# A change to a kernel

A Trainium2 kernel in raw Bass. Each change is traced through the code before it is run; then its result is given, and at the end why.

## The inputs

From the reference program:

~~~python
D_MODEL = 1024
BATCH = 1
SEQ = 256
DEPTH = 2
CHUNK = 64
Q_BLOCK = 128
D_FF = 2816
C_CONV = 512
CONV_WIDTH = 31
N_HEADS = 8
NOPE_DIM = 64
ROPE_DIM = 32
QK_DIM = NOPE_DIM + ROPE_DIM
V_DIM = 64
Q_LORA = 256
KV_LORA = 256
ROPE_THETA = 10000.0
EPS = 1e-6
D_IN = 2 * C_CONV + Q_LORA + KV_LORA + ROPE_DIM + 2 * D_MODEL
kernel_name = 'hybrid_conformer_mla_gated'
_drawn_inputs = setup_inputs
def setup_inputs(seed: int = 0) -> dict:
    key = jax.random.key(seed)
    ks = jax.random.split(key, 32)
    def nrm(k, shape, fan_in):
        return jax.random.normal(k, shape, jnp.float32) * fan_in ** -0.5
    def gain(k, shape):
        return 1.0 + 0.05 * jax.random.normal(k, shape, jnp.float32)
    def small(k, shape, s):
        return s * jax.random.normal(k, shape, jnp.float32)
    x = jax.random.normal(ks[0], (BATCH, SEQ, D_MODEL), jnp.float32)
    offset = jax.random.randint(ks[1], (BATCH, 1), 0, 1024, dtype=jnp.int32)
    positions = offset + jnp.arange(SEQ, dtype=jnp.int32)[None, :]
    return {
        'x': x,
        'positions': positions,
        'ffn1_norm': gain(ks[2], (DEPTH, D_MODEL)),
        'ffn1_w_gate': nrm(ks[3], (DEPTH, D_MODEL, D_FF), D_MODEL),
        'ffn1_w_up': nrm(ks[4], (DEPTH, D_MODEL, D_FF), D_MODEL),
        'ffn1_w_down': nrm(ks[5], (DEPTH, D_FF, D_MODEL), D_FF),
        'mix_norm': gain(ks[6], (DEPTH, D_MODEL)),
        'w_in': nrm(ks[7], (DEPTH, D_MODEL, D_IN), D_MODEL),
        'gate_bias': small(ks[8], (DEPTH, 2, D_MODEL), 0.1),
        'conv_w': nrm(ks[9], (DEPTH, CONV_WIDTH, C_CONV), CONV_WIDTH),
        'conv_b': small(ks[10], (DEPTH, C_CONV), 0.02),
        'conv_ln_g': gain(ks[11], (DEPTH, C_CONV)),
        'conv_ln_b': small(ks[12], (DEPTH, C_CONV), 0.02),
        'w_conv_out': nrm(ks[13], (DEPTH, C_CONV, D_MODEL), C_CONV),
        'cq_norm': gain(ks[14], (DEPTH, Q_LORA)),
        'ckv_norm': gain(ks[15], (DEPTH, KV_LORA)),
        'w_uq': nrm(ks[16], (DEPTH, Q_LORA, N_HEADS * QK_DIM), Q_LORA),
        'w_ukv': nrm(ks[17], (DEPTH, KV_LORA, N_HEADS * (NOPE_DIM + V_DIM)), KV_LORA),
        'q_norm': gain(ks[18], (DEPTH, QK_DIM)),
        'k_norm': gain(ks[19], (DEPTH, QK_DIM)),
        'w_mla_out': nrm(ks[20], (DEPTH, N_HEADS * V_DIM, D_MODEL), N_HEADS * V_DIM),
        'w_out': nrm(ks[21], (DEPTH, D_MODEL, D_MODEL), D_MODEL),
        'ffn2_norm': gain(ks[22], (DEPTH, D_MODEL)),
        'ffn2_w_gate': nrm(ks[23], (DEPTH, D_MODEL, D_FF), D_MODEL),
        'ffn2_w_up': nrm(ks[24], (DEPTH, D_MODEL, D_FF), D_MODEL),
        'ffn2_w_down': nrm(ks[25], (DEPTH, D_FF, D_MODEL), D_FF),
    }
def setup_inputs(seed=0):
    import zlib
    import numpy as np
    out = dict(_drawn_inputs(seed))
    spreads = {}
    factors = {'gate_bias': 3.198,
     'conv_b': 2.993,
     'conv_ln_b': 6.404,
     'cq_norm': 8.0,
     'ckv_norm': 7.192,
     'q_norm': 8.0,
     'k_norm': 8.0}
    for name, (base, spread) in spreads.items():
        noise = np.random.default_rng([zlib.crc32(name.encode()), seed]).standard_normal(out[name].shape)
        drawn = base * np.exp(spread * noise) if base else spread * noise
        out[name] = __import__('jax').numpy.asarray(drawn.astype(out[name].dtype))
    for name, factor in factors.items():
        out[name] = (out[name] * factor).astype(out[name].dtype)
    return out
~~~

## The kernel

This version passes the check below. Parts that the changes do not touch are left out, as marked.

~~~python
from contextlib import ExitStack
import numpy as np
import concourse.bass as bass
from concourse import mybir
ALU = mybir.AluOpType
ACT = mybir.ActivationFunctionType
AX = mybir.AxisListType
F32 = mybir.dt.float32
F32R = mybir.dt.float32r
BF16 = mybir.dt.bfloat16
I32 = mybir.dt.int32
P = 128
DEPTH = 2
D = 1024
SEQ = 256
TT = SEQ // P
# ... lines 17 to 20 left out
C = 512
CT = C // P
W = 31
H = 8
NOPE, ROPE, VD = 64, 32, 64
QK = NOPE + ROPE
# ... lines 27 to 32 left out
EPS = 1e-6
SCALE = float(QK) ** -0.5
MASKED = -1e30
UNIT = 4 * PR
RAW = 3
RING = 6
LEAD = 5
U_FFN = 3 * NCH
U_MIX = 24
U_LAYER = 2 * U_FFN + U_MIX
# ... lines 43 to 53 stand in the diff
V_W = 0
V_CB = CT * W
V_LG = V_CB + CT
V_LB = V_LG + CT
# ... lines 58 to 60 left out
V_N = V_QK + 2
# ... lines 62 to 75 left out
def trunk(nc, a):
    with ExitStack() as ctx:
        def sb(name, shape, dt=F32):
            return ctx.enter_context(nc.sbuf_tensor(name, shape, dt))
        def sem(name):
            return ctx.enter_context(nc.semaphore(name))
        raw = sb("raw", [P, RAW, UNIT])
        whi = sb("whi", [P, RING, UNIT], F32R)
        wlo = sb("wlo", [P, RING, UNIT], F32R)
# ... lines 85 to 92 left out
        ktok = sb("ktok", [P, TT, H, QK])
        vtok = sb("vtok", [P, TT, H, VD])
        cu = sb("cu", [P, CT, W - 1 + SEQ])
        cacc = sb("cacc", [P, CT, SEQ])
        qkT = sb("qkT", [P, 2, 2 * SEQ])
        pT = sb("pT", [P, 2, 3 * P])
        bias = sb("bias", [P, C])
# ... lines 100 to 102 left out
        vec = sb("vec", [P, V_N])
# ... lines 104 to 107 left out
        small = sb("small", [P, 96 + TT * ROPE])
        expo = sb("expo", [P, 1])
        zero = sb("zero", [P, C], BF16)
        ss = small[:, 0:2]
        ms = small[:, 2:4]
        rs = small[:, 4:6]
        ss4 = small[:, 6:10]
        rs4 = small[:, 10:14]
# ... lines 116 to 124 stand in the diff
        gu = gates[:, 1, 0:TT * FC].rearrange("p (t f) -> p t f", t=TT)
        pr = gates[:, :, 2 * D - PR:2 * D]
        junk = gates[:, :, 0:H * QK]
        qtok = htok[:, 0:TT * H * QK].rearrange("p (t h d) -> p t h d", t=TT, h=H)
        otok = gain[:, :].rearrange("p (t n) -> p t n", t=TT)
# ... lines 130 to 132 left out
        prob = tail.rearrange("p (t k) -> p t k", t=TT)
        csq = cu[:, :, W - 1:W - 1 + SEQ]
        bank = ctx.enter_context(nc.psum_tensor("bank", [P, 8, 512], F32))
        raw_landed = [sem(f"raw_landed{i}") for i in range(RAW)]
        whi_ready = sem("whi_ready")
        wlo_ready = sem("wlo_ready")
# ... lines 139 to 165 left out
        pr_ready = sem("pr_ready")
        kr_ready = sem("kr_ready")
# ... lines 168 to 173 left out
        lat_lo = sem("lat_lo")
        tanh_ready = sem("tanh_ready")
        cu_ready = sem("cu_ready")
        q_done = sem("q_done")
        kv_done = sem("kv_done")
        q_ready = sem("q_ready")
# ... lines 180 to 182 left out
        qk_ms = sem("qk_ms")
        qk_rs = sem("qk_rs")
        qk_norm = sem("qk_norm")
        pool_step = sem("pool_step")
        gate_done = sem("gate_done")
        gate_sum = sem("gate_sum")
        gate_ready = sem("gate_ready")
        qkt_done = sem("qkt_done")
# ... lines 191 to 197 stand in the diff
        pt_ready = sem("pt_ready")
        pv_done = sem("pv_done")
        o_ready = sem("o_ready")
# ... lines 201 to 203 left out
        tap = sem("tap")
# ... lines 205 to 229 left out
        def unit_waits(eng, l, u):
            eng.wait_ge(wlo_ready, l * U_LAYER + u + (RAW + 1))
        def unit_released(eng, l, u):
            eng.wait_ge(unit_free, l * U_LAYER + u + (RING + 1))
# ... lines 234 to 237 left out
        def per_norm_half(l, n, t, h):
            return l * (6 * TT) + ((n * TT + t) * 2 + h + 1)
        def slot(u, n):
# ... lines 241 to 246 stand in the diff
            with eng.Fori(0, (NCH - 3) // 2) as i:
                pair(i * 2 + 1, 1)
                pair(i * 2 + 2, 2)
            last()
        @block.sync
        def _(sp):
            def place(l, u, u0, pairs):
                sp.wait_ge(wlo_ready, l * U_LAYER + u + 1)
                for dst, src in pairs:
                    sp.dma_start(dst, src).then_inc(raw_landed[slot(u0, RAW)], 16)
# ... lines 257 to 269 left out
            def load_gain(l, n):
                sp.wait_ge(h_ready, l * (3 * TT) + (n * TT + 1))
                sp.dma_start(gain[:, :], norms[n][bass.ds(l, 1), :].to_broadcast([P, D])).then_inc(gain_landed, 16)
# ... lines 273 to 293 left out
            with sp.Fori(0, DEPTH) as l:
# ... lines 295 to 297 left out
                sp.dma_start(vec[:, :], a["vec"][l]).then_inc(vec_landed, 16)
                for n, w in enumerate((a["q_norm"], a["k_norm"])):
                    sp.dma_start(qkg[:, n, :], w[bass.ds(l, 1), NOPE:QK].to_broadcast([P, ROPE])).then_inc(vec_landed, 16)
                for h in range(2):
                    block_of(l, UM + M_PR + h, a["w_in"], 4 * h * P, 4, O1, PR)
                def conv_units(base, j):
# ... lines 304 to 312 stand in the diff
                for h in range(2):
                    block_of(l, UM + M_MLA + h, a["w_mla_out"], 2 * h * P, 2, 0, D)
                for h in range(2):
                    block_of(l, UM + M_CO + h, a["w_conv_out"], 2 * h * P, 2, 0, D)
# ... lines 317 to 325 left out
        def _(pool):
# ... lines 327 to 332 left out
            def root(out, in_):
                return nc.gpsimd.tensor_tensor(out, in_, expo[:, :].to_broadcast([P, out.shape[-1]]), ALU.pow)
            def norm(l, n):
                for t in range(TT):
                    pool.wait_ge(ms_ready, per_norm(l, n, t))
                    root(rs[:, t:t + 1], ms[:, t:t + 1]).then_inc(rs_ready, 1)
            with pool.Fori(0, DEPTH) as l:
# ... lines 340 to 382 left out
                root(rs4, ss4).then_inc(pr_rs, 1)
                pool.wait_ge(vec_landed, (l + 1) * 48)
                pool.wait_ge(trig_ready, (l + 1) * 2)
                pool.wait_ge(pr_ready, (l + 1) * 2)
# ... lines 387 to 391 left out
                def seen():
# ... lines 393 to 409 left out
                for t in range(TT):
                    step(nc.gpsimd.tensor_tensor(qtok[:, t, :, NOPE:QK], qtok[:, t, :, NOPE:QK],
                                                 qkg[:, 0:1, :].to_broadcast([P, H, ROPE]), ALU.mult))
                seen()
                rotate(qtok[:, :, :, NOPE:NOPE + HALF], qtok[:, :, :, NOPE + HALF:QK],
# ... lines 415 to 424 stand in the diff
        @block.tensor
        def _(pe):
            def products(out, lhs, rhs, start, stop, skip=False):
                (lh, ll), (rh, rl) = lhs, rhs
                nc.tensor.matmul(out, lh, rh, start=start, stop=False, skip_group_check=skip)
                nc.tensor.matmul(out, lh, rl, start=False, stop=False, skip_group_check=skip)
                return nc.tensor.matmul(out, ll, rh, start=False, stop=stop, skip_group_check=skip)
# ... lines 432 to 437 left out
            def gT(k, t):
                return gThi[:, k, t * P:(t + 1) * P], gTlo[:, k, t * P:(t + 1) * P]
            def wt(u0, n, k, row, cols):
                return view(whi, u0, n, k)[:, row, cols], view(wlo, u0, n, k)[:, row, cols]
# ... lines 442 to 454 left out
            def ffn(l, f):
                n = 2 * f
                def gate_up(c, c0, t):
                    if not isinstance(c, int) or c > 0:
                        pe.wait_ge(gu_ready, per_ffn(l, f, c - 1, t))
                    for h in range(2):
                        if isinstance(c, int) and c == 0:
                            pe.wait_ge(nlo, per_norm_half(l, n, t, h))
                        if t == 0:
                            unit_waits(pe, l, unit_gu(f, c, h))
# ... lines 465 to 534 left out
            def conv_in(l, j, base, b0, between=None):
                for g in range(2):
                    u = UM + base + g
                    unit_waits(pe, l, u)
                    for ct in range(2):
                        if between and (g, ct) == (1, 0):
                            between(l)
                        for k in range(KD):
                            ins = products(bank[:, b0 + g, ct * SEQ:(ct + 1) * SEQ],
                                           wt(u, 2048, KD, k, slice(ct * P, (ct + 1) * P)), hT(k),
                                           start=(k == 0), stop=(k == KD - 1))
                    ins.then_inc(unit_free, 1)
            def head_turn(l, h):
                if h == 0:
                    pe.wait_ge(pool_step, (l + 1) * N_ROT)
                    pe.wait_ge(qk_norm, (l + 1) * 2)
                else:
                    pe.wait_ge(qkt_ready, l * (2 * H) + 2 * h)
                for j, tok in enumerate((qtok, ktok)):
                    for t in range(TT):
                        o = j * SEQ + t * P
                        ins = nc.tensor.transpose(bank[0:QK, 4, o:o + P], tok[:, t, h, :], ident[:, :])
# ... lines 557 to 564 stand in the diff
                                 stop=True).then_inc(s_done, 1)
            def head_probs(l, h):
                pe.wait_ge(exp_ready, l * H + h + 1)
                if h:
                    pe.wait_ge(pt_ready, l * H + h)
                nc.tensor.transpose(bank[:, 6, 0:P], prob[:, 0, 0:P], ident[:, :])
                nc.tensor.transpose(bank[:, 6, P:2 * P], prob[:, 1, 0:P], ident[:, :])
# ... lines 572 to 583 stand in the diff
                    if i in between:
                        between[i]()
                    if t == 0:
                        unit_waits(pe, l, u + i)
# ... lines 588 to 594 left out
                    elif i == units - 1:
                        ins.then_inc(done, 1)
            def mean(l):
                pe.wait_ge(tap, (l + 1) * N_TAP)
# ... lines 599 to 603 left out
            def mixer(l):
                for t in range(TT):
                    norm(l, 1, t)
                    for h in range(2):
                        u = UM + M_PR + h
                        if t == 0:
                            unit_waits(pe, l, u)
                        pe.wait_ge(nlo, per_norm_half(l, 1, t, h))
                        for k in range(4):
                            for m in range(2):
                                ins = products(bank[:, 2 * t + m, 0:PR // 2], hT(4 * h + k, t),
                                               wt(u, 4 * PR, 4, k, slice(m * PR // 2, (m + 1) * PR // 2)),
                                               start=(h == 0 and k == 0), stop=(h == 1 and k == 3))
                        if t == 1:
                            ins.then_inc(unit_free, 1)
# ... lines 619 to 635 stand in the diff
                    if t == 0:
                        unit_waits(pe, l, UM + M_UKV)
                        pe.wait_ge(lat_lo, l * 4 + 4)
# ... lines 639 to 667 stand in the diff
                                           start=(kh == 0 and k == 0), stop=(kh == 1 and k == 3))
                        if t == 1:
# ... lines 670 to 686 stand in the diff
                for t in range(TT):
                    if t == 0:
                        pe.wait_ge(o_ready, (l + 1) * H)
                    for k in range(4):
                        ins = nc.tensor.transpose(bank[:, 4 + t, k * P:(k + 1) * P], otok[:, t, k * P:(k + 1) * P],
# ... lines 692 to 725 left out
            pe.sem_inc(unit_free, RING)
# ... lines 727 to 734 left out
        def _(act):
            def split(l, u0, turns=0):
                n = (l * (U_LAYER // RAW) + turns + (u0 // RAW + 1)) * 32
                act.wait_ge(raw_landed[slot(u0, RAW)], n)
                act.wait_ge(unit_free, l * U_LAYER + turns * RAW + (u0 + 1))
                nc.scalar.activation(whi[:, slot(u0, RING), 0:USED[u0]], raw[:, slot(u0, RAW), 0:USED[u0]],
                                     ACT.Copy).then_inc(whi_ready, 1)
            def norm_squares(l, n, t):
# ... lines 743 to 745 left out
                nc.scalar.activation(htok[:, t * D:(t + 1) * D], x[:, t, :], ACT.Square,
                                     accum_out=ss[:, t:t + 1]).then_inc(sq_ready, 1)
# ... lines 748 to 802 left out
            def mixer(l):
                s = iter(range(UM + LEAD, UM + U_MIX + LEAD))
                def one():
                    split(l, next(s))
                def load_bias(g):
                    act.dma_start(bias[:, :], a["gate_bias"][l, g // 2:g // 2 + 1, (g % 2) * C:(g % 2 + 1) * C]
                                  .to_broadcast([P, C])).then_inc(bias_landed, 16)
# ... lines 810 to 813 left out
                for t in range(TT):
# ... lines 815 to 819 left out
                    nc.scalar.activation(pr[:, t, :].rearrange("p (m n) -> p m n", m=2),
                                         bank[:, 2 * t:2 * t + 2, 0:PR // 2], ACT.Copy).then_inc(pr_ready, 1)
                    act.wait_ge(pr_ready, l * 2 + t + 1)
                    for j in range(2):
                        nc.scalar.activation(junk[:, t, j * QL:(j + 1) * QL], pr[:, t, j * QL:(j + 1) * QL], ACT.Square,
                                             accum_out=ss4[:, 2 * t + j:2 * t + j + 1]).then_inc(pr_sq, 1)
                one()
                one()
                act.wait_ge(vec_landed, (l + 1) * 48)
                for j in range(2):
                    act.wait_ge(lat_tr, l * 2 + j + 1)
# ... lines 831 to 864 stand in the diff
                                             ACT.Copy).then_inc(kv_ready, 1)
                    act.wait_ge(pool_step, l * N_ROT + 7)
                    nc.scalar.activation(ktok[:, t, 1:H, NOPE:QK],
                                         ktok[:, t, 0:1, NOPE:QK].to_broadcast([P, H - 1, ROPE]),
                                         ACT.Copy).then_inc(kr_ready, 1)
                act.wait_ge(kv_ready, (l + 1) * 8)
                act.wait_ge(qk_sum, l * 2 + 1)
                squares = junk.rearrange("p t (h d) -> p t h d", h=H)
                for t in range(TT):
                    nc.scalar.activation(squares[:, t, :, NOPE:QK],
                                         krope[:, t:t + 1, :].to_broadcast([P, H, ROPE]), ACT.Square)
                nc.scalar.activation(squares[:, :, :, 0:NOPE], ktok[:, :, :, 0:NOPE],
# ... lines 877 to 882 stand in the diff
                        nc.scalar.activation(qkT[0:QK, h % 2, j * SEQ:(j + 1) * SEQ],
# ... lines 884 to 895 stand in the diff
                    nc.scalar.activation(pT[:, h % 2, :], bank[:, 6, 0:3 * P], ACT.Copy).then_inc(pt_ready, 1)
                def gate_tanh(g):
                    for t in range(TT):
                        act.wait_ge(gate_sum, l * 8 + (g * 2 + t + 1))
                        o = gates[:, t, g * C:(g + 1) * C]
                        nc.scalar.activation(o, o, ACT.Tanh, scale=0.5).then_inc(gate_ready, 1)
                    if g < 3:
                        load_bias(g + 1)
# ... lines 904 to 926 stand in the diff
                for t in range(TT):
                    act.wait_ge(ot_done, l * 2 + t + 1)
                    nc.scalar.activation(hThi[:, 0:4, t * P:(t + 1) * P],
                                         bank[:, 4 + t, :].rearrange("p (k n) -> p k n", k=4),
                                         ACT.Copy).then_inc(ot_hi, 1)
                gate_tanh(3)
                one()
                act.dma_start(gain[:, :], norms[2][bass.ds(l, 1), :].to_broadcast([P, D])).then_inc(gain_landed, 16)
                load_tables(ACT.Silu, 89)
                act.wait_ge(ln_ready, l + 1)
                for ct in range(CT):
                    nc.scalar.activation(cacc[:, ct, :], cacc[:, ct, :], ACT.Silu,
                                         scale=vec[:, V_LG + ct:V_LG + ct + 1],
                                         bias=vec[:, V_LB + ct:V_LB + ct + 1]).then_inc(act_silu, 1)
                act.wait_ge(act_silu, (l + 1) * CT)
                nc.scalar.activation(gThi[:, :, :], cacc[:, :, :], ACT.Copy).then_inc(c_hi, 1)
                one()
                one()
                for t in range(TT):
                    for h in range(2):
                        act.wait_ge(yt_done, l * 4 + t * 2 + h + 1)
                        nc.scalar.activation(hThi[:, 4 * h:4 * h + 4, t * P:(t + 1) * P],
                                             bank[:, 2 * t + h, :].rearrange("p (k n) -> p k n", k=4),
                                             ACT.Copy).then_inc(yt_hi, 1)
# ... lines 951 to 958 left out
            act.dma_start(x[:, 1, :], a["x"][0, P:SEQ, :]).then_inc(x_landed[1], 16)
# ... lines 960 to 974 left out
        def _(dve):
            def split(l, u0, turns=0):
                dve.wait_ge(whi_ready, l * U_LAYER + turns * RAW + (u0 + 1))
                n = USED[u0]
                nc.vector.tensor_tensor(wlo[:, slot(u0, RING), 0:n], raw[:, slot(u0, RAW), 0:n],
                                        whi[:, slot(u0, RING), 0:n].bitcast(F32),
                                        ALU.subtract).then_inc(wlo_ready, 1)
# ... lines 982 to 1000 left out
            def residual(l, stage, t, b0, u_last):
# ... lines 1002 to 1005 left out
                nc.vector.scalar_tensor_tensor(out=x[:, t, :], in0=bank[:, b0:b0 + 2, :].rearrange("p b n -> p (b n)"),
                                               scalar=0.5, in1=x[:, t, :], op0=ALU.mult,
                                               op1=ALU.add).then_inc(x_new, 1)
            def ffn(l, f):
                def mul(c, t):
# ... lines 1011 to 1013 left out
                    nc.vector.tensor_tensor(gu[:, t, :], sgate[:, t, :], bank[:, 4 + t, FC:2 * FC],
                                            ALU.mult).then_inc(gu_ready, 1)
# ... lines 1016 to 1053 left out
            def mixer(l):
                s = iter(range(UM + LEAD, UM + U_MIX + LEAD))
                done = [0]
                seen = {}
# ... lines 1058 to 1068 stand in the diff
                        if k == 0:
                            ins = nc.vector.tensor_scalar(o, i, w, None, ALU.mult)
                        else:
                            ins = nc.vector.scalar_tensor_tensor(out=o, in0=i, scalar=w, in1=o, op0=ALU.mult,
# ... lines 1073 to 1079 stand in the diff
                    for _ in range(n):
                        now = [w for ct, w in work.items() if w and ct // 2 < len(ready)][:2]
                        if now:
                            conv(*now[turn[0] % len(now)].pop(0))
                            turn[0] += 1
                ready = []
                def conv_gate(j, b0):
                    dve.wait_ge(tanh_ready, l * 2 + j + 1)
                    nc.vector.scalar_tensor_tensor(out=cu[:, 2 * j:2 * j + 2, W - 1:W - 1 + SEQ],
                                                   in0=cacc[:, 2 * j:2 * j + 2, :], scalar=1.0,
                                                   in1=bank[:, b0, :].rearrange("p (c n) -> p c n", c=2),
                                                   op0=ALU.add, op1=ALU.mult).then_inc(cu_ready, 1)
                    dve.wait_ge(cu_ready, l * 2 + j + 1)
                    ready.append(j)
                dve.wait_ge(pr_sq, (l + 1) * 4)
                nc.vector.tensor_scalar(ss4, ss4, 1.0 / QL, EPS, ALU.mult, ALU.add).then_inc(pr_ms, 1)
                dve.wait_ge(pr_rs, l + 1)
                lat = pr[:, :, 0:QL + KVL].rearrange("p t (j n) -> p t j n", j=2)
                nc.vector.tensor_tensor(lat, lat, rs4.rearrange("p (t j) -> p t j", t=2).unsqueeze(3)
                                        .to_broadcast([P, TT, 2, QL]), ALU.mult).then_inc(pr_norm, 1)
                one()
                dve.wait_ge(vec_landed, (l + 1) * 48)
                for j in range(2):
                    dve.wait_ge(lat_hi, l * 4 + 2 * j + 2)
                    for k in range(2):
                        nc.vector.scalar_tensor_tensor(out=gTlo[:, 2 * j + k, :],
                                                       in0=bank[:, 6 + j, k * SEQ:(k + 1) * SEQ],
                                                       scalar=vec[:, V_CQ + 2 * j + k:V_CQ + 2 * j + k + 1],
# ... lines 1108 to 1157 stand in the diff
                    for t in range(TT):
                        if t == 0:
                            dve.wait_ge(gate_done, l * 4 + g + 1)
                            dve.wait_ge(bias_landed, l * 64 + 16 * (g + 1))
                        else:
# ... lines 1163 to 1190 stand in the diff
                nc.vector.tensor_tensor(cacc[:, :, :], cacc[:, :, :],
                                        bank[:, 3:4, 0:SEQ].to_broadcast([P, CT, SEQ]),
                                        ALU.subtract).then_inc(xc_ready, 1)
                head_out(H - 1)
# ... lines 1195 to 1200 left out
                def gated(t, half, b0, ready_sem):
                    o = gates[:, t, half * D:(half + 1) * D]
                    nc.vector.scalar_tensor_tensor(out=o, in0=o, scalar=1.0,
                                                   in1=bank[:, b0:b0 + 2, :].rearrange("p b n -> p (b n)"),
                                                   op0=ALU.add, op1=ALU.mult).then_inc(ready_sem, 1)
                dve.wait_ge(var_done, l + 1)
                nc.vector.tensor_scalar(ms, bank[:, 6, SEQ:SEQ + TT], EPS, None, ALU.add).then_inc(lnv_ready, 1)
                dve.wait_ge(lnr_ready, l + 1)
                for t in range(TT):
                    nc.vector.tensor_scalar(diag[:, t, :], ident[:, :], rs[:, t:t + 1], float(C), ALU.mult,
                                            ALU.mult).then_inc(diag_ready, 1)
                dve.wait_ge(lnb_done, l + 1)
# ... lines 1213 to 1218 stand in the diff
                gated(0, 1, 2, ym_ready)
                dve.wait_ge(c_hi, l + 1)
                rest(gTlo[:, :, :], cacc[:, :, :], gThi[:, :, :]).then_inc(c_lo, 1)
                nc.vector.memset(small[:, 90:91], 0.0).then_inc(vec_used, 1)
# ... lines 1223 to 1226 left out
                for t in range(TT):
# ... lines 1228 to 1234 left out
                    for h in range(2):
                        o = gates[:, t, h * C:(h + 1) * C]
                        nc.vector.tensor_tensor(o, o, gates[:, t, D + h * C:D + (h + 1) * C],
                                                ALU.add).then_inc(y_ready, 1)
# ... lines 1239 to 1252 left out
            dve.sem_inc(wlo_ready, RAW)
# ... lines 1254 to 1285 left out
def kernel(**inputs):
# ... lines 1287 to 1291 left out
    taps = np.asarray(inputs["conv_w"]).reshape(DEPTH, W, CT, P).transpose(0, 3, 2, 1).reshape(DEPTH, P, CT * W)
# ... lines 1293 to 1305 left out
~~~

## The check

Each version is built for the chip and then run in the instruction-level simulator with its race detector on. The run must end, and the outputs must be finite and agree with the reference within bounds. A version can fail by a data race, a semaphore race, a deadlock, NaN or inf, wrong values, a read of memory that it has not written, or a refusal by the build. The simulator fills memory that was never written with NaN and refuses most reads of bytes that still belong to an earlier tile. The race detector takes semaphore waits and drains, with what follows from them, as order. Queue order serves between TensorE's matmuls and transposes, except in the row-tile case below; on another engine it does not order a compute instruction's write after an earlier compute instruction's read, whatever the distance. It also counts as data races, when nothing orders them, two engines on one PSUM bank and 32-partition quadrant, reads included; two matmuls from different row tiles of one tiling mode into one bank and quadrant; and two Pool instructions in which different Q7 cores both read or both write the same 16 partitions, the cores being counted from each operand's start partition. A wait on an engine's compute instruction covers its earlier compute instructions. Most reads of SBUF or PSUM bytes last written under another tensor's name are refused, padding included.

## Change 1, to the kernel above

~~~diff
--- before.py
+++ after.py
@@ -43,11 +43,12 @@
 UB = (0, U_FFN + U_MIX)
 UM = U_FFN
 assert U_LAYER % RING == 0 and U_LAYER % RAW == 0
-M_PR, M_C01, M_C23, M_UQ, M_UKV, M_G, M_MLA, M_CO, M_WO = 0, 2, 4, 6, 7, 8, 16, 18, 20
+M_PR, M_C01, M_UQ, M_UKV, M_C23, M_G, M_MLA, M_CO, M_WO = 0, 2, 4, 5, 6, 8, 16, 18, 20
 USED = [2048] * U_LAYER
 USED[UM + M_PR] = USED[UM + M_PR + 1] = 4 * PR
 USED[UM + M_UQ] = 2 * H * QK
-EARLY_TAPS = (14, 8, 8)
+EARLY_TAPS = (10, 8)
+POOL_FIRST, POOL_LAST = UM + 11, UM + 20
 N_TAP = CT * (W + 1)
 N_ROPE = 36
 N_ROT = 15
@@ -116,9 +117,8 @@
         ssqk = small[:, 14:46]
         rsqk = small[:, 46:78]
         krope = small[:, 96:96 + TT * ROPE].rearrange("p (t d) -> p t d", t=TT)
-        qscale = ssqk[:, 0:16]
-        mx = small[:, 78:80]
-        nmx = small[:, 80:82]
+        neg_qscale = ssqk[:, 0:16]
+        neg_max = small[:, 80:82]
         psum_h = small[:, 82:84]
         rsum = (small[:, 84:86], small[:, 86:88])
         sgate = gates[:, 0, 0:TT * FC].rearrange("p (t f) -> p t f", t=TT)
@@ -191,7 +191,6 @@
         qkt_ready = sem("qkt_ready")
         s_done = sem("s_done")
         max_ready = sem("max_ready")
-        nmx_ready = sem("nmx_ready")
         exp_ready = sem("exp_ready")
         rsum_ready = sem("rsum_ready")
         pt_done = sem("pt_done")
@@ -241,6 +240,10 @@
             return u % n
         def view(t, u0, n, k):
             return t[:, slot(u0, RING), 0:n].rearrange("p (k n) -> p k n", k=k)
+        def q_pieces(t):
+            if t == 0:
+                return (bank[:, 0, :], 0, 512), (bank[:, 1, 0:256], 512, H * QK)
+            return (bank[:, 1, 256:512], 0, 256), (bank[:, 2, :], 256, H * QK)
         block = ctx.enter_context(nc.Block())
         def chunks(eng, f, first, pair, last):
             first()
@@ -304,9 +307,9 @@
                     for g in range(2):
                         block_of(l, UM + base + g, a["w_in"], 0, KD, g * C + j * 256, 256)
                 conv_units(M_C01, 0)
-                conv_units(M_C23, 1)
                 block_of(l, UM + M_UQ, a["w_uq"], 0, 2, 0, H * QK)
                 block_of(l, UM + M_UKV, a["w_ukv"], 0, 2, 0, H * (NOPE + VD))
+                conv_units(M_C23, 1)
                 for g in range(4):
                     for h in range(2):
                         block_of(l, UM + M_G + 2 * g + h, a["w_in"], 4 * h * P, 4, O4 + g * C, C)
@@ -415,10 +418,16 @@
                        *(cossin[:, i].unsqueeze(2).to_broadcast([P, TT, H, HALF]) for i in range(2)),
                        rot[:, 0], rot[:, 1])
                 assert steps == N_ROT
-                pool.wait_ge(qk_ms, l * 2 + 1)
-                root(rsqk[:, 0:16], ssqk[:, 0:16]).then_inc(qk_rs, 1)
                 pool.wait_ge(qk_ms, l * 2 + 2)
                 root(rsqk[:, 16:32], ssqk[:, 16:32]).then_inc(qk_rs, 1)
+                root(rsqk[:, 0:16], ssqk[:, 0:16]).then_inc(qk_rs, 1)
+                unit_waits(pool, l, POOL_FIRST - 1)
+                for u in range(POOL_FIRST, POOL_LAST + 1):
+                    n = USED[u]
+                    pool.wait_ge(whi_ready, l * U_LAYER + u + 1)
+                    nc.gpsimd.tensor_tensor(wlo[:, slot(u, RING), 0:n], raw[:, slot(u, RAW), 0:n],
+                                            whi[:, slot(u, RING), 0:n].bitcast(F32),
+                                            ALU.subtract).then_inc(wlo_ready, 1)
                 pool.wait_ge(lnv_ready, l + 1)
                 root(rs, ms).then_inc(lnr_ready, 1)
                 norm(l, 2)
@@ -557,8 +566,10 @@
                 ins.then_inc(qkt_done, 1)
             def head_scores(l, h):
                 pe.wait_ge(qkt_ready, l * (2 * H) + 2 * h + 2)
-                if h:
-                    pe.wait_ge(max_ready, l * (2 * H) + 2 * h)
+                if h > 1:
+                    pe.wait_ge(o_ready, l * H + h - 1)
+                elif h:
+                    pe.wait_ge(max_ready, l * (2 * H) + 2)
                 q = qkT[0:QK, h % 2, :]
                 nc.tensor.matmul(bank[:, 5, 0:P], q[:, 0:P], q[:, SEQ:SEQ + P], start=True, stop=True)
                 nc.tensor.matmul(bank[:, 5, P:3 * P], q[:, P:2 * P], q[:, SEQ:2 * SEQ], start=True,
@@ -572,12 +583,15 @@
                 nc.tensor.transpose(bank[:, 6, 2 * P:3 * P], prob[:, 1, P:2 * P], ident[:, :]).then_inc(pt_done, 1)
             def head_values(l, h):
                 pe.wait_ge(pt_ready, l * H + h + 1)
-                if h:
+                if h + 1 < H:
+                    pe.wait_ge(max_ready, l * (2 * H) + 2 * h + 4)
+                else:
                     pe.wait_ge(o_ready, l * H + h)
                 p = pT[:, h % 2, :]
-                nc.tensor.matmul(bank[:, 7, 0:VD], p[:, 0:P], vtok[:, 0, h, :], start=True, stop=True)
-                nc.tensor.matmul(bank[:, 7, VD:2 * VD], p[:, P:2 * P], vtok[:, 0, h, :], start=True, stop=False)
-                nc.tensor.matmul(bank[:, 7, VD:2 * VD], p[:, 2 * P:3 * P], vtok[:, 1, h, :], start=False,
+                o = bank[:, 5, 3 * P:3 * P + 2 * VD]
+                nc.tensor.matmul(o[:, 0:VD], p[:, 0:P], vtok[:, 0, h, :], start=True, stop=True)
+                nc.tensor.matmul(o[:, VD:2 * VD], p[:, P:2 * P], vtok[:, 0, h, :], start=True, stop=False)
+                nc.tensor.matmul(o[:, VD:2 * VD], p[:, 2 * P:3 * P], vtok[:, 1, h, :], start=False,
                                  stop=True).then_inc(pv_done, 1)
             def rows_out(l, u, units, lhs, t, b0, done, between={}):
                 for i in range(units):
@@ -619,17 +633,14 @@
                         elif h == 1:
                             ins.then_inc(pr_done, 1)
                 conv_in(l, 0, M_C01, 4, between=latents_turn)
-                pe.wait_ge(pr_ready, (l + 1) * 2)
-                conv_in(l, 1, M_C23, 0)
                 for t in range(TT):
                     if t == 0:
                         unit_waits(pe, l, UM + M_UQ)
                         pe.wait_ge(lat_lo, l * 4 + 2)
-                        pe.wait_ge(cu_ready, l * 2 + 2)
+                        pe.wait_ge(pr_ready, (l + 1) * 2)
                     for k in range(2):
-                        for m in range(2):
-                            ins = products(bank[:, 2 * t + m, 0:4 * QK], gT(k, t),
-                                           wt(UM + M_UQ, 2 * H * QK, 2, k, slice(m * 4 * QK, (m + 1) * 4 * QK)),
+                        for b, c0, c1 in q_pieces(t):
+                            ins = products(b, gT(k, t), wt(UM + M_UQ, 2 * H * QK, 2, k, slice(c0, c1)),
                                            start=(k == 0), stop=(k == 1))
                     ins.then_inc(unit_free if t else q_done, 1)
                 for t in range(TT):
@@ -639,29 +650,29 @@
                         pe.wait_ge(cu_ready, l * 2 + 1)
                     for k in range(2):
                         for m in range(2):
-                            ins = products(bank[:, 4 + 2 * t + m, :], gT(2 + k, t),
+                            ins = products(bank[:, 3 + 2 * t + m, :], gT(2 + k, t),
                                            wt(UM + M_UKV, 2048, 2, k, slice(m * 512, (m + 1) * 512)),
                                            start=(k == 0), stop=(k == 1))
                     ins.then_inc(unit_free if t else kv_done, 1)
+                pe.wait_ge(q_ready, (l + 1) * 4)
+                conv_in(l, 1, M_C23, 0)
                 for u8 in range(8):
                     g, kh = u8 // 2, u8 % 2
                     b0 = 2 if g % 2 == 0 else 0
                     u = UM + M_G + u8
                     if u8 == 0:
                         pe.wait_ge(kv_ready, l * 8 + 8)
-                    if u8 > 1:
-                        head_turn(l, u8 - 1)
+                    else:
+                        head_turn(l, u8)
                     for t in range(TT):
-                        if u8 == 1 and t == 1:
+                        if u8 == 0 and t == 1:
                             head_turn(l, 0)
                         if t == 0:
                             unit_waits(pe, l, u)
                         if kh == 0:
-                            if g == 0:
-                                pe.wait_ge(q_ready, l * 4 + 4)
-                            elif g == 1:
-                                pe.wait_ge(q_ready, l * 4 + 2)
-                            else:
+                            if g == 1:
+                                pe.wait_ge(cu_ready, l * 2 + 2)
+                            elif g > 1:
                                 pe.wait_ge(gate_sum, l * 8 + ((g - 2) * 2 + t + 1))
                         for k in range(4):
                             ins = products(bank[:, b0 + t, :], hT(4 * kh + k, t), wt(u, 2048, 4, k, slice(0, 512)),
@@ -670,17 +681,14 @@
                             ins.then_inc(unit_free, 1)
                         elif kh == 1:
                             ins.then_inc(gate_done, 1)
-                        if t == 0 and u8 > 1:
-                            head_probs(l, u8 - 2)
-                        if (t == 0 and u8 > 1) or (t == 1 and u8 == 1):
-                            head_scores(l, u8 - 1)
-                        if t == 0 and u8 == 7:
-                            head_turn(l, H - 1)
-                    if u8 >= 2:
-                        head_values(l, u8 - 2)
-                head_scores(l, H - 1)
-                head_probs(l, H - 2)
-                head_values(l, H - 2)
+                        if t == 0 and u8:
+                            head_probs(l, u8 - 1)
+                            head_scores(l, u8)
+                        if t == 1:
+                            if u8:
+                                head_values(l, u8 - 1)
+                            else:
+                                head_scores(l, 0)
                 head_probs(l, H - 1)
                 mean(l)
                 head_values(l, H - 1)
@@ -831,34 +839,29 @@
                     for k in range(2):
                         nc.scalar.activation(gThi[:, 2 * j + k, :], bank[:, 6 + j, k * SEQ:(k + 1) * SEQ], ACT.Copy,
                                              scale=vec[:, V_CQ + 2 * j + k:V_CQ + 2 * j + k + 1]).then_inc(lat_hi, 1)
+                one()
                 unit_released(act, l, UM + M_C01 + 1)
                 nc.scalar.activation(cacc[:, 0:2, :].rearrange("p c n -> p (c n)"), bank[:, 5, :], ACT.Tanh,
                                      scale=0.5).then_inc(tanh_ready, 1)
                 one()
-                one()
-                unit_released(act, l, UM + M_C23 + 1)
-                nc.scalar.activation(cacc[:, 2:4, :].rearrange("p c n -> p (c n)"), bank[:, 1, :], ACT.Tanh,
-                                     scale=0.5).then_inc(tanh_ready, 1)
-                one()
-                for t in range(TT):
-                    if t == 0:
-                        act.wait_ge(q_done, l + 1)
-                    else:
-                        unit_released(act, l, UM + M_UQ)
-                    for m in range(2):
-                        nc.scalar.activation(qtok[:, t, 4 * m:4 * m + 4, :].rearrange("p h d -> p (h d)"),
-                                             bank[:, 2 * t + m, 0:4 * QK], ACT.Copy).then_inc(q_ready, 1)
+                for t in range(TT):
+                    for b, c0, c1 in q_pieces(t):
+                        if t == 0 and c0 == 0:
+                            act.wait_ge(q_done, l + 1)
+                        else:
+                            unit_released(act, l, UM + M_UQ)
+                        nc.scalar.activation(qtok[:, t, :, :].rearrange("p h d -> p (h d)")[:, c0:c1], b,
+                                             ACT.Copy).then_inc(q_ready, 1)
                 act.wait_ge(q_ready, (l + 1) * 4)
                 nc.scalar.activation(junk, qtok.rearrange("p t h d -> p t (h d)"),
                                      ACT.Square).then_inc(qk_sq, 1)
-                one()
                 for t in range(TT):
                     if t == 0:
                         act.wait_ge(kv_done, l + 1)
                     else:
                         unit_released(act, l, UM + M_UKV)
                     for m in range(2):
-                        kv = bank[:, 4 + 2 * t + m, :].rearrange("p (h d) -> p h d", h=4)
+                        kv = bank[:, 3 + 2 * t + m, :].rearrange("p (h d) -> p h d", h=4)
                         nc.scalar.activation(ktok[:, t, 4 * m:4 * m + 4, 0:NOPE], kv[:, :, 0:NOPE],
                                              ACT.Copy).then_inc(kv_ready, 1)
                         nc.scalar.activation(vtok[:, t, 4 * m:4 * m + 4, :], kv[:, :, NOPE:NOPE + VD],
@@ -877,6 +880,11 @@
                                      ACT.Square).then_inc(qk_sq, 1)
                 one()
                 one()
+                unit_released(act, l, UM + M_C23 + 1)
+                nc.scalar.activation(cacc[:, 2:4, :].rearrange("p c n -> p (c n)"), bank[:, 1, :], ACT.Tanh,
+                                     scale=0.5).then_inc(tanh_ready, 1)
+                one()
+                one()
                 def head_copy(h):
                     act.wait_ge(qkt_done, l * H + h + 1)
                     for j in range(2):
@@ -884,12 +892,10 @@
                                              bank[0:QK, 4, j * SEQ:(j + 1) * SEQ], ACT.Copy,
                                              scale=vec[0:QK, V_QK + j:V_QK + j + 1]).then_inc(qkt_ready, 1)
                 def head_exp(h):
-                    act.wait_ge(nmx_ready, l * H + h + 1)
-                    nc.scalar.activation(prob[:, 0, 0:P], prob[:, 0, 0:P], ACT.Exp, bias=nmx[:, 0:1],
-                                         scale=qscale[:, h:h + 1],
+                    act.wait_ge(max_ready, l * (2 * H) + 2 * h + 2)
+                    nc.scalar.activation(prob[:, 0, 0:P], prob[:, 0, 0:P], ACT.Exp, bias=neg_max[:, 0:1], scale=-1.0,
                                          accum_out=psum_h[:, 0:1])
-                    nc.scalar.activation(prob[:, 1, :], prob[:, 1, :], ACT.Exp, bias=nmx[:, 1:2],
-                                         scale=qscale[:, H + h:H + h + 1],
+                    nc.scalar.activation(prob[:, 1, :], prob[:, 1, :], ACT.Exp, bias=neg_max[:, 1:2], scale=-1.0,
                                          accum_out=psum_h[:, 1:2]).then_inc(exp_ready, 1)
                 def head_probs(h):
                     act.wait_ge(pt_done, l * H + h + 1)
@@ -904,23 +910,17 @@
                 def load_tables(function, column):
                     nc.scalar.activation(small[:, column:column + 1], expo[:, :], function)
                 load_tables(ACT.Exp, 88)
-                for u8 in range(8):
-                    if u8 >= 1 and u8 != 2:
-                        head_copy(u8 - 1)
+                one()
+                head_copy(0)
+                for u8 in range(1, 8):
                     if u8 == 1:
                         head_exp(0)
-                        head_copy(1)
+                    head_copy(u8)
                     one()
-                    if u8 >= 2:
-                        head_probs(u8 - 2)
-                    if u8 % 2 == 0 and u8:
+                    head_probs(u8 - 1)
+                    if u8 % 2 == 0:
                         gate_tanh(u8 // 2 - 1)
-                    if u8 == 7:
-                        head_copy(H - 1)
-                    if u8 > 1:
-                        head_exp(u8 - 1)
-                head_probs(H - 2)
-                head_exp(H - 1)
+                    head_exp(u8)
                 head_probs(H - 1)
                 act.wait_ge(xc_ready, l + 1)
                 nc.scalar.activation(csq, cacc[:, :, :], ACT.Square).then_inc(csq_ready, 1)
@@ -1058,11 +1058,13 @@
                 def one():
                     split(l, next(s))
                 def conv(ct, k):
-                    if ct in seen:
-                        dve.wait_ge(tap, l * N_TAP + seen[ct])
-                    o = cacc[:, ct, :]
+                    half = ct % 2
+                    if half in seen:
+                        dve.wait_ge(tap, l * N_TAP + seen[half])
+                    o = bank[:, 7, half * SEQ:(half + 1) * SEQ]
                     if k == W:
-                        ins = nc.vector.tensor_scalar(o, o, 0.5, vec[:, V_CB + ct:V_CB + ct + 1], ALU.mult, ALU.add)
+                        ins = nc.vector.tensor_scalar(cacc[:, ct, :], o, 0.5, vec[:, V_CB + ct:V_CB + ct + 1], ALU.mult,
+                                                      ALU.add)
                     else:
                         i = cu[:, ct, k:k + SEQ]
                         w = vec[:, V_W + ct * W + k:V_W + ct * W + k + 1]
@@ -1073,7 +1075,7 @@
                                                                  op1=ALU.add)
                     ins.then_inc(tap, 1)
                     done[0] += 1
-                    seen[ct] = done[0]
+                    seen[half] = done[0]
                 work = {ct: [(ct, k) for k in range(W + 1)] for ct in range(CT)}
                 turn = [0]
                 def taps(n):
@@ -1108,50 +1110,55 @@
                                                        in1=gThi[:, 2 * j + k, :].bitcast(F32), op0=ALU.mult,
                                                        op1=ALU.subtract).then_inc(lat_lo, 1)
                 one()
+                one()
                 conv_gate(0, 4)
+                dve.wait_ge(lat_lo, (l + 1) * 4)
                 one()
                 taps(EARLY_TAPS[0])
-                one()
-                conv_gate(1, 0)
-                one()
-                tok = ktok[:, :, :, :]
-                for j in range(2):
+                def sums(j):
                     dve.wait_ge(qk_sq, l * 2 + j + 1)
-                    sums = ssqk[:, 16 * j:16 * j + 16]
-                    nc.vector.tensor_reduce(sums, junk.rearrange("p t (h d) -> p t h d", h=H), AX.X,
+                    of = ssqk[:, 16 * j:16 * j + 16]
+                    nc.vector.tensor_reduce(of, junk.rearrange("p t (h d) -> p t h d", h=H), AX.X,
                                             ALU.add).then_inc(qk_sum, 1)
                     dve.wait_ge(qk_sum, l * 2 + j + 1)
-                    nc.vector.tensor_scalar(sums, sums, 1.0 / QK, EPS, ALU.mult, ALU.add).then_inc(qk_ms, 1)
-                    taps(EARLY_TAPS[1 + j])
-                    if j:
-                        dve.wait_ge(qk_rs, l * 2 + 2)
-                        nc.vector.tensor_scalar(qscale, rsqk[:, 0:16], SCALE, None, ALU.mult).then_inc(qk_norm, 1)
-                        dve.wait_ge(kr_ready, (l + 1) * 2)
-                        r = rsqk[:, 16:32].rearrange("p (t h) -> p t h", t=TT).unsqueeze(3)
-                        nc.vector.tensor_tensor(tok, tok, r.to_broadcast([P, TT, H, QK]), ALU.mult).then_inc(qk_norm, 1)
-                    one()
+                    nc.vector.tensor_scalar(of, of, 1.0 / QK, EPS, ALU.mult, ALU.add).then_inc(qk_ms, 1)
+                sums(0)
+                taps(EARLY_TAPS[1])
+                sums(1)
+                one()
+                dve.wait_ge(qk_rs, l * 2 + 1)
+                dve.wait_ge(kr_ready, (l + 1) * 2)
+                tok = ktok[:, :, :, :]
+                r = rsqk[:, 16:32].rearrange("p (t h) -> p t h", t=TT).unsqueeze(3)
+                nc.vector.tensor_tensor(tok, tok, r.to_broadcast([P, TT, H, QK]), ALU.mult).then_inc(qk_norm, 1)
+                one()
+                conv_gate(1, 0)
+                assert next(s) == POOL_FIRST
+                for u in range(POOL_FIRST + 1, POOL_LAST + 1):
+                    next(s)
+                dve.wait_ge(qk_rs, l * 2 + 2)
+                nc.vector.tensor_scalar(neg_qscale, rsqk[:, 0:16], -SCALE, None, ALU.mult).then_inc(qk_norm, 1)
                 def head_max(h):
                     dve.wait_ge(s_done, l * H + h + 1)
                     if h:
                         dve.wait_ge(pt_done, l * H + h)
+                    if h == 0:
+                        dve.wait_ge(qk_norm, (l + 1) * 2)
                     nc.vector.memset(small[:, 94:95], 0.0)
                     nc.vector.tensor_tensor_reduce(out=prob[:, 0, 0:P], in0=bank[:, 5, 0:P], in1=mask[:, P:2 * P],
-                                                   scale=1.0, scalar=-3e38, op0=ALU.add, op1=ALU.max,
-                                                   accum_out=mx[:, 0:1]).then_inc(max_ready, 1)
+                                                   scale=neg_qscale[:, h:h + 1], scalar=3e38, op0=ALU.add,
+                                                   op1=ALU.min, accum_out=neg_max[:, 0:1]).then_inc(max_ready, 1)
                     nc.vector.tensor_tensor_reduce(out=prob[:, 1, :], in0=bank[:, 5, P:3 * P], in1=mask[:, :],
-                                                   scale=1.0, scalar=-3e38, op0=ALU.add, op1=ALU.max,
-                                                   accum_out=mx[:, 1:2]).then_inc(max_ready, 1)
-                    dve.wait_ge(max_ready, l * (2 * H) + 2 * h + 2)
-                    nc.vector.scalar_tensor_tensor(out=nmx, in0=mx, scalar=-1.0,
-                                                   in1=qscale.rearrange("p (t h) -> p t h", t=TT)[:, :, h],
-                                                   op0=ALU.mult, op1=ALU.mult).then_inc(nmx_ready, 1)
+                                                   scale=neg_qscale[:, H + h:H + h + 1], scalar=3e38, op0=ALU.add,
+                                                   op1=ALU.min, accum_out=neg_max[:, 1:2]).then_inc(max_ready, 1)
                 def head_sum(h):
                     dve.wait_ge(exp_ready, l * H + h + 1)
                     nc.vector.reciprocal(rsum[h % 2], psum_h).then_inc(rsum_ready, 1)
                 def head_out(h):
                     dve.wait_ge(pv_done, l * H + h + 1)
                     dve.wait_ge(rsum_ready, l * H + h + 1)
-                    nc.vector.tensor_tensor(otok[:, :, h * VD:(h + 1) * VD], bank[:, 7, 0:2 * VD].rearrange("p (t d) -> p t d", t=TT),
+                    nc.vector.tensor_tensor(otok[:, :, h * VD:(h + 1) * VD],
+                                            bank[:, 5, 3 * P:3 * P + 2 * VD].rearrange("p (t d) -> p t d", t=TT),
                                             rsum[h % 2].unsqueeze(2).to_broadcast([P, TT, VD]),
                                             ALU.mult).then_inc(o_ready, 1)
                 def gate_bias(g):
@@ -1163,28 +1170,18 @@
                             unit_released(dve, l, UM + M_G + 2 * g + 1)
                         nc.vector.tensor_tensor(gates[:, t, g * C:(g + 1) * C], bank[:, (2 if g % 2 == 0 else 0) + t, :],
                                                 bias[:, :], ALU.add).then_inc(gate_sum, 1)
-                for u8 in range(8):
-                    if u8 == 1:
-                        head_max(0)
-                        one()
-                        one()
-                        head_max(1)
-                        one()
-                    taps(6)
-                    if u8 % 2 == 0 and u8:
+                taps(14)
+                head_max(0)
+                for u8 in range(1, 8):
+                    taps(7)
+                    if u8 > 1:
+                        head_out(u8 - 2)
+                    if u8 % 2 == 0:
                         gate_bias(u8 // 2 - 1)
-                    if u8 > 1:
-                        one()
-                    if u8 > 2:
-                        head_max(u8 - 1)
-                    if u8:
-                        taps(6)
-                    if u8 >= 2:
-                        head_out(u8 - 2)
-                    if u8 >= 1:
-                        head_sum(u8 - 1)
+                    head_sum(u8 - 1)
+                    head_max(u8)
+                    taps(7)
                 taps(CT * W)
-                head_max(H - 1)
                 head_out(H - 2)
                 head_sum(H - 1)
                 dve.wait_ge(mean_done, l + 1)
@@ -1213,6 +1210,7 @@
                 nc.vector.tensor_tensor(cacc[:, :, :], cacc[:, :, :],
                                         bank[:, 6:7, 0:SEQ].to_broadcast([P, CT, SEQ]),
                                         ALU.mult).then_inc(ln_ready, 1)
+                unit_waits(dve, l, POOL_LAST)
                 one()
                 dve.wait_ge(gate_ready, (l + 1) * 8)
                 dve.wait_ge(mla_done, l + 1)
~~~

### Trace

1. Hunks in order.
   - Unit order becomes C01=2,3, UQ=4, UKV=5, C23=6,7. `EARLY_TAPS` has two entries. Pool is given units UM+11..UM+20.
   - `neg_qscale` takes `ssqk[:, 0:16]`, `neg_max` takes `small[:, 80:82]`. `mx` and `nmx_ready` go.
   - `q_pieces` packs q into banks 0, 1, 2. The loads are reordered.
   - Pool does the k root first, then the q root, then ten subtracts that increment `wlo_ready`.
   - Attention output moves from bank 7 to bank 5 columns 384:512. Waits in `head_scores` and `head_values` change.
   - PE runs UQ, UKV (banks 3..6), then C23. The head pipeline shifts by one.
   - ACT reorders its splits, copies and tanh. Exp takes `scale=-1.0`.
   - DVE accumulates conv in bank 7, fuses scale and min in `head_max`, reorders the heads, and waits on `POOL_LAST` before a late split.

2. Unit order. PE increments `unit_free` for C01 (UM+2,3), UQ (4), UKV (5), C23 (6,7), and then u8 (8..15). The loads follow the same order, and `USED[UM + M_UQ]` moves with the constant. 2*8*96 = 1536 columns give two k rows of 768. The counts agree.

3. q pieces: t=0 is 512+256 = 768, and t=1 is 256+512 = 768. Could ACT read bank 1 while PE writes its other half for t=1? ACT waits `q_done` only for `t == 0 and c0 == 0`, which is bank 0. The bank 1 piece takes `unit_released(act, l, UM + M_UQ)`, after t=1. The t=1 start clears bank 1's bits, but t=0's group is complete and its data stays. No conflict.

4. Banks before the heads. UQ writes 0..2 after `pr_ready` (l+1)*2. UKV writes 3,4 then 5,6: bank 3 is freed by the same `pr_ready`, 4 and 5 by `cu_ready` l*2+1, bank 6 by `lat_lo` l*4+4. C23 writes 0,1 after `q_ready` (l+1)*4. Gate g=0 writes 2,3 after `kv_ready` l*8+8, g=1 writes 0,1 after `cu_ready` l*2+2, and g=2 and 3 wait on `gate_sum`. Each reader is covered.

5. Bank 7 conv. Latent j=1 stood in bank 7. DVE waits `lat_hi` (ACT's read) and then its own `lat_lo` (l+1)*4 before the first tap. Old output matmuls into bank 7 are gone, and mean on PE waits `tap` (l+1)*N_TAP before later PE work. Operands: `in0=cu` is SBUF, `in1=o` is PSUM, one PSUM input, fp32 written, as the Trainium skill's PSUM page allows.

6. Do ct 0 and ct 2 collide in half 0? `now` takes the first two nonempty cts. ct 2 appears only once ct 0 or ct 1 is empty. With turns alternating, ct 0 empties first, then [1,2], then [2,3]. If ct 0 is done, ct 2's first write waits `tap` at `seen[0]`, the k==W read of ct 0; ct 3 likewise follows ct 1. Each later tap waits the prior one on its half. Counts: 10+8+14+7*14 = 130 requested by the end of the head loop against 128, and `if now` absorbs the rest. The write of `cacc[:, ct]` at k==W follows the self-wait on `cu_ready` after conv_gate's read.

7. Does mean's bank 3 write meet gate_bias(2)? Cumulative taps are 32 before u8=1 and 116 after u8=6. Tap 128 falls in the last `taps(7)` of u8=7, after gate_bias(2) in u8=6. Waiting on that tap covers the earlier read.

8. Bank 5 now holds scores and outputs. scores(1) waits `max_ready` 2, so head_max(0) has read. scores(h>1) waits `o_ready` h-1, meaning head_out(h-2). On DVE that sits in trip h, after head_max(h-1) in trip h-1, so both reads are covered. values(h) waits `max_ready` 2h+4, head_max(h+1); its preceding scores(h+1) already waited head_out(h-1). values(7) waits `o_ready` 7. Start flags clear the bank's bits, but scores are single matmuls and the only accumulating pair (`start=True`, then `start=False`) is consecutive. The ot transposes into bank 5 wait `o_ready` (l+1)*H. Closed for h = 0, middle and 7.

9. Single buffers. head_max(h) overwrites `prob` and `neg_max` after `pt_done` h, which PE reaches after `exp_ready` h. ACT's exp(h) overwrites `psum_h` after `max_ready` 2h+2, and head_sum(h-1) precedes head_max(h) on DVE. `rsum[h%2]` is rewritten after `exp_ready` h+1, whose `max_ready` wait covers head_out(h-2). qkT and pT pairs are freed by PE order behind `qkt_done` and `pt_done`.

10. Scaling. k root is first, so `qk_rs` l*2+1 serves `rsqk[:, 16:32]`. `neg_qscale` overwrites ssqk only after `qk_rs` l*2+2, when both roots have read it. head_max(0) waits `qk_norm` 2 for its own pointer. With (score+mask)*(-q), masked entries become about +1e30 times a positive factor and min yields -max; exp(-prob + neg_max) equals exp(s - max). Is an AP `scale` accepted, and applied after op0? The Trainium skill's VectorE page allows [P,1] scalar operands but does not describe this instruction's wiring. Immediate and pointer are both fp32. Nothing printed refuses it; this remains a risk.

11. Splits. DVE takes UM+5, 6, 7, 8, 9, 10, and `next(s)` then equals UM+11, so the assert holds. Pool waits unit UM+10's `wlo_ready`, and DVE waits POOL_LAST before UM+21, so the two incrementers never overlap. A split in the left-out lines 1195 to 1200 cannot be seen; before the change, DVE's shown calls up to head_out reached UM+20, which fits. Pool reads raw and whi after `whi_ready`. The wlo slot is free because ACT waited `unit_free`. Operands are SBUF and cores stay on their own partitions.

12. Deadlock. ACT splits 5,6 / 7 / 8 / 9,10 / 11,12 / 13 / 14..20, the same 16. UM+13 needs wlo UM+10 and unit UM+7: DVE splits 9 and 10 before conv_gate(1), and C23 needs wlo UM+7, split before conv_gate(0). UM+14 needs Pool's UM+11 and unit UM+8, released before scores(0). Trip u8=2: ACT's copy(2) needs turn(2), which follows values(0), needing pt_ready 1 and head_max(1). Those need scores(1) and probs(0), both available. scores(2) waits head_out(0), which DVE does before gate_bias(0) and head_max(2). UM+20 needs unit UM+14 from u8=6 and Pool's UM+17. At the end head_max(7) precedes mean's taps, head_out(6) and values(7). Pool finishes UM+20 before `lnv_ready`, and ACT has issued that split already. No cycle.

13. Weighing. No race, cycle or stale read emerges from the printed lines. The riskiest new access is bank 5 shared by scores and outputs, closed by `pe.wait_ge(max_ready, l * (2 * H) + 2 * h + 4)` and the `o_ready` wait. The remaining doubt is the pointer `scale` (a refusal or wrong values). The forecast is a pass.

Verdict before the run: it passes the check (chance of passing: 79 in 100).

### Result

The version passed the check. It also gave the right result on a Trainium2 chip.

## Why change 1 passed

A near version failed with a data race:

~~~text
PsumBankConflict: PSUM bank conflict (core 0): PE WRITE(bank) and the earlier DVE READ(bank) both use PSUM bank 5, partitions 0-31, and nothing orders them: the earlier instruction is DVE instruction #312 and engine PE is only synchronized with DVE instructions through #311.
Prior Instruction I-5465 : DVE TensorTensor wait:S[rsum_ready]>=R[DVE_tmp_5368] out=[dt.float32@gain_set+384:[[1024, 128], [512, 2], [1, 64]]] in=[dt.float32@bank_set+2944:[[4096, 128], [1, 128]], dt.float32@small_set+84:[[160, 128], [1, 2], [0, 64]]] op=AluOpType.mult  update:S[o_ready]++1
[cut]
~~~

From that version to this one:

~~~diff
--- before.py
+++ after.py
@@ -569,4 +569,6 @@
                 if h > 1:
                     pe.wait_ge(o_ready, l * H + h - 1)
+                elif h:
+                    pe.wait_ge(max_ready, l * (2 * H) + 2)
                 q = qkT[0:QK, h % 2, :]
                 nc.tensor.matmul(bank[:, 5, 0:P], q[:, 0:P], q[:, SEQ:SEQ + P], start=True, stop=True)
@@ -582,5 +584,8 @@
             def head_values(l, h):
                 pe.wait_ge(pt_ready, l * H + h + 1)
-                pe.wait_ge(max_ready, l * (2 * H) + 2 * min(h + 1, H - 1) + 2)
+                if h + 1 < H:
+                    pe.wait_ge(max_ready, l * (2 * H) + 2 * h + 4)
+                else:
+                    pe.wait_ge(o_ready, l * H + h)
                 p = pT[:, h % 2, :]
                 o = bank[:, 5, 3 * P:3 * P + 2 * VD]
~~~

Bank 5 now holds both the scores and the head outputs, so each PE write into columns 384:512 must follow the DVE read of the previous head's output. The place most easily missed is the last head. In trip 7 DVE issues `head_max(u8)`, then `taps(7)`, and only after the loop `head_out(H - 2)`. No later `head_max` exists to cover that read. The line that keeps it right is `pe.wait_ge(o_ready, l * H + h)` in the `else` of `head_values`: with h = 7 it needs seven increments, the seventh from `head_out(6)`.

The near version waited on `max_ready` at `2 * min(h + 1, H - 1) + 2`, which is 16 for h = 7, met by `head_max(7)` before the read. The message fits: `gain_set+384` is 6 * 64, so the read is `head_out(6)`, and `bank_set+2944` is 5 * 512 + 384. The write is likely `head_values(7)`. PE was ordered only through DVE #311, likely the last tap, which `mean` waits for; #312 is the read. For h below 7 both forms give 2h + 4.

The deciding rule is in the message and the Trainium skill's PSUM page: two engines on one bank and quadrant need an order, whatever the columns.

The trace in hindsight. Step 8 decided it: it placed scores and outputs in one bank, tested the first, middle and last heads, and closed the last with "values(7) waits `o_ready` 7". Recounted, that value is reached by `head_out(6)`. 

The counts hold: 130 taps requested by the end of the head loop against 128, DVE splits UM+5 to UM+10, 16 ACT splits, and tap 128 in the last `taps(7)`.

The result settles step 10's open doubt: the pointer `scale` is accepted, and the values agree in the simulator and on the chip. Steps 7 and 11 rested partly on left-out lines, for where `mean` writes and for any split in the omitted DVE lines.

To carry over. When a pipelined loop's outputs move into a PSUM bank shared with another stage, check the last trip separately: a wait on the next trip's step no longer covers the read when that step does not exist.
